# A change to a kernel

A Trainium2 kernel in raw Bass. Each change is traced through the code before it is run; then its result is given, and at the end why.

## The inputs

From the reference program:

~~~python
D_MODEL = 1024
BATCH = 1
SEQ = 512
DEPTH = 2
DEC_BATCH = 8
DEC_SEQ = 8
PAST_LEN = 2048
PAGE_SIZE = 128
N_HEADS = D_MODEL // 64
QK_NOPE = 64
QK_ROPE = 32
V_HEAD = 64
KV_LORA = D_MODEL // 4
Q_LORA = 3 * D_MODEL // 4
LATENT = KV_LORA + QK_ROPE
ROPE_THETA = 10000.0
ATTN_SCALE = (QK_NOPE + QK_ROPE) ** -0.5
Q_BLOCK = 128
D_POOL = D_MODEL
POOL_WINDOWS = (2, 4, 8, 16)
N_POOL_GROUPS = 4
POOL_GW = D_POOL // N_POOL_GROUPS
POOL_CTX = 15
D_FF = ((8 * D_MODEL // 3 + 127) // 128) * 128
CONV_W = 3
N_IN = Q_LORA + KV_LORA + QK_ROPE + D_POOL + 2 * D_MODEL
EPS = 1e-6
kernel_name = 'hybrid_pool_mla_convffn_decoder_step'
_drawn_inputs = setup_inputs
def setup_inputs(seed: int = 0) -> dict:
    key = jax.random.key(seed)
    ks = iter(list(jax.random.split(key, 32)))
    def nrm(shape, scale=1.0):
        return jax.random.normal(next(ks), shape, jnp.float32) * scale
    def gain(shape):
        return 1.0 + nrm(shape, 0.01)
    n_pages = PAST_LEN // PAGE_SIZE
    n_used = DEC_BATCH * n_pages
    n_phys = n_used + n_used // 4
    return {
        'x_prompt': nrm((BATCH, SEQ, D_MODEL)),
        'x_sample': nrm((DEC_BATCH, DEC_SEQ, D_MODEL)),
        'cache_latent': nrm((DEPTH, n_phys, PAGE_SIZE, LATENT)),
        'state_pool': nrm((DEPTH, DEC_BATCH, POOL_CTX, D_POOL)),
        'state_conv': nrm((DEPTH, DEC_BATCH, CONV_W - 1, 2 * D_FF)),
        'page_table': jax.random.permutation(next(ks), n_phys)[:n_used].reshape(DEC_BATCH, n_pages).astype(jnp.int32),
        'c_prompt': nrm((BATCH, D_MODEL)),
        'c_sample': nrm((DEC_BATCH, D_MODEL)),
        'w_ada': nrm((DEPTH, D_MODEL, 6 * D_MODEL), 0.5 * D_MODEL ** -0.5),
        'b_ada': nrm((DEPTH, 6 * D_MODEL), 0.01),
        'g_attn': gain((DEPTH, D_MODEL)),
        'w_in': nrm((DEPTH, D_MODEL, N_IN), D_MODEL ** -0.5),
        'g_q': gain((DEPTH, Q_LORA)),
        'w_uq': nrm((DEPTH, Q_LORA, N_HEADS * (QK_NOPE + QK_ROPE)), Q_LORA ** -0.5),
        'g_kv': gain((DEPTH, KV_LORA)),
        'w_uk': nrm((DEPTH, KV_LORA, N_HEADS, QK_NOPE), KV_LORA ** -0.5),
        'w_uv': nrm((DEPTH, KV_LORA, N_HEADS, V_HEAD), KV_LORA ** -0.5),
        'w_pool': nrm((DEPTH, N_POOL_GROUPS, POOL_GW, POOL_GW), POOL_GW ** -0.5),
        'pool_scale': gain((DEPTH, D_POOL)),
        'w_out': nrm((DEPTH, D_MODEL, D_MODEL), D_MODEL ** -0.5),
        'g_ffn': gain((DEPTH, D_MODEL)),
        'w_up': nrm((DEPTH, D_MODEL, 2 * D_FF), D_MODEL ** -0.5),
        'w_conv': nrm((DEPTH, CONV_W, 2 * D_FF), CONV_W ** -0.5),
        'b_conv': nrm((DEPTH, 2 * D_FF), 0.01),
        'w_down': nrm((DEPTH, D_FF, D_MODEL), D_FF ** -0.5),
        'g_final': gain((D_MODEL,)),
    }
def setup_inputs(seed=0):
    import zlib
    import numpy as np
    out = dict(_drawn_inputs(seed))
    spreads = {}
    factors = {'cache_latent': 4.098,
     'b_ada': 3.213,
     'g_attn': 5.98,
     'g_q': 27.622,
     'g_kv': 27.04,
     'pool_scale': 24.2,
     'g_ffn': 19.848,
     'b_conv': 22.733,
     'g_final': 30.28}
    for name, (base, spread) in spreads.items():
        noise = np.random.default_rng([zlib.crc32(name.encode()), seed]).standard_normal(out[name].shape)
        drawn = base * np.exp(spread * noise) if base else spread * noise
        out[name] = jnp.asarray(drawn.astype(out[name].dtype))
    for name, factor in factors.items():
        out[name] = (out[name] * factor).astype(out[name].dtype)
    return out
~~~

## The kernel

This version passes the check below. Parts that the changes do not touch are left out, as marked.

~~~python
import numpy as np
import concourse.bass as bass
from concourse import mybir
F32 = mybir.dt.float32
F32R = mybir.dt.float32r
I32 = mybir.dt.int32
ALU = mybir.AluOpType
ACT = mybir.ActivationFunctionType
AX = mybir.AxisListType
D = 1024
DEPTH = 2
TP, NB, NS = 512, 8, 8
TS = NB * NS
T = TP + TS
HT = T // 2
PAST, PAGE = 2048, 128
NPG = PAST // PAGE
NH, DN, DR, DV = 16, 64, 32, 64
# ... lines 19 to 22 left out
CTX = 15
DF = 2816
EPS = 1e-6
KD, KQ, KF = D // 128, QL // 128, DF // 128
# ... lines 27 to 31 left out
NC = 1 + NB
# ... lines 33 to 39 left out
P_GA, P_GF, P_PS, P_BA, P_GQ, P_GK, P_ALL = 0, 8, 16, 24, 72, 78, 80
class Signal:
    def __init__(self, sem, per_layer, ahead=0):
        self.sem, self.per_layer, self.ahead = sem, per_layer, ahead
    def at(self, l, k):
        return l * self.per_layer + (k + self.ahead)
def build(nc, A, O):
# ... lines 47 to 58 left out
    ident = keep("ident", [128, 128])
    ident_r = keep("ident_r", [128, 128], F32R)
    ones = keep("ones", [128, 128])
    causal = keep("causal", [128, 128])
    causal_s = keep("causal_s", [128, 2 * TS - NS])
    ramp = keep("ramp", [128, 4, 16])
    par = keep("par", [128, P_ALL])
    convp = keep("convp", [128, 2, 2 * 2 * KF])
    conv_prev = keep("conv_prev", [128, 2 * NB, 2 * KF])
# ... lines 68 to 70 left out
    cond = keep("cond", [128, KD, 32])
    g_fin = keep("g_fin", [128, KD])
    eps = keep("eps", [128, 1])
    softm = keep("softm", [128, 48])
    tab = keep("tab", [1, NB * NPG], I32)
# ... lines 76 to 78 left out
    tmp = keep("tmp", [128, 2, T])
    arena = place[0]
    def at(name, shape, off, dt=F32):
        return nc.alloc_sbuf_tensor_at(name, shape, dt, offset=off)
    B = T * 4
# ... lines 84 to 113 left out
    xs = at("xs", [128, KD, TS], cq_at + 4 * B)
# ... lines 115 to 127 left out
    rows = at("rows", [128, 17, 128], q_at)
    pool_prev = at("pool_prev", [128, NB * CTX, KD], q_at + 17 * 512)
# ... lines 130 to 165 left out
    rows_next = at("rows_next", [128, 17, 128], arena + 2 * KD * B + 2 * KF * B)
    conv_rows = at("conv_rows", [126, 7, 128], arena)
    rows_in = at("rows_in", [128, 5, D], arena)
    c_rows = at("c_rows", [NC, D], arena + 20480)
    gf_rows = at("gf_rows", [KD, 128], arena + 28672)
    yT = at("yT", [128, KD, T], arena)
    y_rows = at("y_rows", [128, 2, D], arena + KD * B)
    PS = nc.alloc_psum_tensor("PS", [128, 8, 512], F32)
    def signal(name, per_layer=0, ahead=0):
        return Signal(nc.alloc_semaphore(name), per_layer, ahead)
# ... lines 176 to 187 left out
    N_TILE = dict(qkv=10, u=8, uq=12, pool=8, g=16, uk=8, uv=4, out=8, up=44, down=8)
# ... lines 189 to 200 stand in the diff
    ada_ev, ada_T, mod_ev = signal("ada_ev", 6, 2), signal("ada_T", 6), signal("mod_ev", 6)
    cond_zero = signal("cond_zero")
    sq, sq_used = signal("sq", 2 * KD), signal("sq_used", 2 * KD, 2)
    ssum, ssum_p, root = signal("ssum", 4), signal("ssum_p", 4), signal("root", 4)
# ... lines 205 to 227 left out
    act_hi_done, act_ready = signal("act_hi_done", KF), signal("act_ready", KF, 1)
# ... lines 229 to 235 stand in the diff
        if n < 2 * KD:
# ... lines 237 to 239 left out
        return PS[:, 2 * (j % 2):2 * (j % 2) + 2, 0:HT]
# ... lines 241 to 259 stand in the diff
                    dst, landed, _ = ada_slot(l, n)
                    sp.dma_start(dst, A["w_ada"][l, 128 * k:128 * k + 128, D * r:D * r + D]).then_inc(landed.sem, 16)
                def ring_load(n):
# ... lines 263 to 266 left out
                    conditioning(l, n)
# ... lines 268 to 277 stand in the diff
                    for r, (name, n) in zip((P_GA, P_GF, P_PS, P_BA, P_GQ, P_GK), (("g_attn", 8), ("g_ffn", 8), ("pool_scale", 8), ("b_ada", 48), ("g_q", 6), ("g_kv", 2))):
                        sp.dma_start(rows[r:r + n, 0, :], A[name][bass.ds(l, 1)].rearrange("a (n p) -> (a n) p", p=128)).then_inc(par_in.sem, 16)
                    wc = A["w_conv"][bass.ds(l, 1)].rearrange("a c (n p) -> (a c n) p", p=128)
# ... lines 281 to 302 stand in the diff
                    ring_load(2 * KD + 2 * u - 3)
                def u_unit(f):
                    unit(l, U_U + f, f % 2, raw[:, f % 2].rearrange("p (k n) -> p k n", k=8),
                         A["w_in"][l, :, C_U + 128 * f:C_U + 128 * f + 128].rearrange("(k p) n -> p k n", p=128))
# ... lines 307 to 316 left out
                with sp.Fori(0, 4) as i:
                    for s in range(2):
                        dst = raw[:, s, 0:768].rearrange("p (k h n) -> p k h n", k=KQ, h=2)
# ... lines 320 to 323 left out
                with sp.Fori(0, 2) as i:
                    for s in range(2):
                        dst = raw[:, s, 0:768].rearrange("p (k h n) -> p k h n", k=KQ, h=4)
# ... lines 327 to 339 left out
                for w, u0 in ((A["w_uk"], U_UK), (A["w_uv"], U_UV)):
                    for s in range(2):
                        unit(l, u0 + s, s, raw[:, s].rearrange("p (k n) -> p k n", k=2),
                             w[bass.ds(l, 1)].rearrange("a (k p) h n -> p (a k) (h n)", p=128)[:, :, 512 * s:512 * s + 512])
                wo = A["w_out"]
                def keys_of(b):
# ... lines 346 to 351 stand in the diff
                sp.wait_ge(k_asm.sem, k_asm.at(l, NH))
# ... lines 353 to 356 left out
                sp.dma_start(wuv[:], A["w_uv"][bass.ds(l, 1)].rearrange("a (k p) h n -> p (a k) (h n)", p=128)).then_inc(wuv_in.sem, 16)
# ... lines 358 to 372 left out
                for w in range(24):
# ... lines 374 to 383 left out
                    if l + 1 < DEPTH and 2 <= w < 2 + 2 * KD:
# ... lines 385 to 389 left out
                        conditioning(l + 1, n)
                    if l + 1 < DEPTH and w == 4:
# ... lines 392 to 397 stand in the diff
                pieces = loads_before(u + 4) - loads_before(u + 2) if not isinstance(i, int) else 0
                act.wait_ge(loaded[slot].sem, 16 * (l * LOADS + loads_before(u + 2) + pieces * i))
                act.wait_ge(unit_used.sem, unit_used.at(l, u + 2 * i - 1))
                nc.scalar.activation(whi[:, slot, 0:width(u)], raw[:, slot, 0:width(u)], ACT.Copy).then_inc(hi_ready.sem, 1)
# ... lines 402 to 424 stand in the diff
            def token_root(l, k):
                act.wait_ge(ssum_p.sem, ssum_p.at(l, k + 1))
                nc.scalar.activation(softm[:, 0:5], PS[:, 6, 384:389], ACT.Sqrt, bias=eps[:, 0:1], scale=1.0 / D).then_inc(root.sem, 1)
            def high_parts(l, k, shift):
                for f in range(KD):
                    act.wait_ge(scaled.sem, scaled.at(l, KD * k + f + 1))
                    nc.scalar.activation(h_hi[:, f, 0:TP], xn[:, f % 4, 0:TP], ACT.Identity, bias=mod[:, shift + f, 0:1], scale=1.0).then_inc(affine.sem, 1)
                    if f == 3:
                        act.wait_ge(scaled_s.sem, scaled_s.at(l, k + 1))
                        nc.scalar.activation(h_hi[:, :, TP:T], xs[:], ACT.Copy).then_inc(affine_s.sem, 1)
# ... lines 435 to 444 left out
            def tile_of(t, f):
                return two(t[:, bass.ds(f, 1), :].rearrange("p a b -> p (a b)"))
            for l in range(DEPTH):
                def conditioned_rows(l, r, dst):
                    act.wait_ge(ada_used.sem, ada_used.at(l, KD * r + KD))
# ... lines 450 to 480 stand in the diff
                def to_ckv(f, s):
                    nc.scalar.activation(tile_of(ckv, f), bank_pair(s), ACT.Copy).then_inc(free["qkv"].sem, 1)
                def tile(u, evac, f):
                    act.wait_ge(unit_used.sem, unit_used.at(l, u + 1))
                    hi(l, u + 2, 0, u % 2)
# ... lines 486 to 491 stand in the diff
                act.wait_ge(kr_p.sem, kr_p.at(l, 1))
# ... lines 493 to 569 left out
                for c in range(KC):
                    for g in range(2):
                        last = nc.scalar.activation(qlat[:, c].rearrange("p b (h g) s -> p g h b s", g=2)[:, g],
# ... lines 573 to 584 left out
                def latent_output(b):
                    act.wait_ge(so_T.sem, so_T.at(l, b + 1))
                    for c in range(KC):
                        last = nc.scalar.activation(olatT[:, c, :, b, :], PS[:, 7, 256 + 128 * c:384 + 128 * c].rearrange("p (h s) -> p h s", h=NH), ACT.Copy)
# ... lines 589 to 629 left out
                def up_tile(j, s):
# ... lines 631 to 643 left out
                    prev = conv_prev[:, :, bass.ds(f, 1)].rearrange("p (b r) o -> p b (r o)", b=NB)
# ... lines 645 to 675 left out
                def down_squares(m):
                    act.wait_ge(x_down.sem, x_down.at(l, m + 1))
                    act.wait_ge(sq_used.sem, sq_used.at(l + 1, m - 1))
                    nc.scalar.activation(tmp[:, m % 2, :], x[:, m, :], ACT.Square).then_inc(sq.sem, 1)
                for w in range(22):
                    hi(l, U_DOWN + 2 + w, 0, w % 2)
                    if w == 1:
                        state_rows()
# ... lines 684 to 695 stand in the diff
                if n < 4:
# ... lines 697 to 701 left out
            act.wait_ge(lat_out.sem, lat_out.at(DEPTH, 0))
            act.wait_ge(last_out.sem, last_out.at(DEPTH, 0))
        @block.gpsimd
        def _(pool):
            pool.sem_inc(lo_ready.sem, 2)
# ... lines 707 to 739 left out
        def _(dve):
# ... lines 741 to 753 left out
            def add_squares(l, k, f, s):
                if not (isinstance(f, int) and f == 0):
                    v.drain()
                dve.wait_ge(sq.sem, sq.at(l, f + (KD * k + 1)))
                if isinstance(f, int) and f == 0:
                    v.tensor_copy(sumsq[:], tmp[:, s, :]).then_inc(sq_used.sem, 1)
                else:
                    v.tensor_tensor(sumsq[:], sumsq[:], tmp[:, s, :], ALU.add).then_inc(sq_used.sem, 1)
            def sum_squares(l):
                add_squares(l, 0, 0, 0)
                add_squares(l, 0, 1, 1)
                with dve.Fori(1, KD // 2 - 1) as i:
                    add_squares(l, 0, 2 * i, 0)
                    add_squares(l, 0, 2 * i + 1, 1)
                add_squares(l, 0, KD - 2, 0)
# ... lines 769 to 777 stand in the diff
                    c = 128 * n
                    w = min(128, T - c)
                    v.tensor_scalar(diag[:, c:c + w], ident[:, 128 - w:128], softm[:, 5 + n:6 + n], None, ALU.mult).then_inc(diag_set.sem, 1)
            def normalise(l, k, gain, shift):
                def samples(ap):
                    return ap.rearrange("p f (b s) -> p f b s", b=NB)
                def each(ap):
                    return ap.unsqueeze(3).broadcast_to([128, KD, NB, NS])
                def scale_tile(f):
                    v.scalar_tensor_tensor(xn[:, f % 4, 0:TP], x[:, f, 0:TP], gain[:, f, 0:1], PS[:, 7, :], ALU.mult, ALU.mult).then_inc(scaled.sem, 1)
# ... lines 788 to 809 stand in the diff
            def residual(l, phase, gate, u0, units, m, s):
                dve.wait_ge(unit_used.sem, unit_used.at(l, u0 + units * (m + 1)))
                xm = flat(x[:, bass.ds(m, 1), :])
                g = mod[:, bass.ds(m + gate, 1), :].rearrange("p a b -> p (a b)")
# ... lines 814 to 819 left out
            for l in range(DEPTH):
                if l == 0:
                    sum_squares(0)
                def modulation(l, r, biased=True):
                    dve.wait_ge(ada_T.sem, ada_T.at(l, r + 1))
# ... lines 825 to 831 stand in the diff
                            last = v.tensor_copy(vector[:, :, c, :], turned[:, :, 0:NC])
                    last.then_inc(mod_ev.sem, 1)
                def first_gain(l):
                    v.drain()
                    dve.wait_ge(par_ev.sem, par_ev.at(l, 1))
# ... lines 837 to 841 left out
                if l == 0:
                    modulation(l, 0, biased=False)
# ... lines 844 to 849 stand in the diff
                    o = US + b * (CTX + NS)
                    v.tensor_copy(uext[:, :, o:o + CTX], pool_prev[:, b * CTX:(b + 1) * CTX, :].rearrange("p r f -> p f r"))
                def latent_squares(src, n, dst, s0):
# ... lines 853 to 866 left out
                for g in range(1, 4):
                    v.drain()
                    last = v.tensor_tensor(two(krope[:]), PS[32 * g:32 * g + 32, 0:2, 0:HT], two(krope[:]), ALU.add)
# ... lines 870 to 876 stand in the diff
                v.tensor_tensor(tmp[0:DR, 1, :], tmp[0:DR, 1, :], rope[0:DR, 1, :], ALU.mult)
                v.tensor_tensor(krope[:], krope[:], rope[0:DR, 0, :], ALU.mult)
                v.drain()
                v.tensor_tensor(krope[:], krope[:], tmp[0:DR, 1, :], ALU.add)
                modulation(l, 3)
                dve.wait_ge(root.sem, root.at(l, 2))
# ... lines 883 to 911 left out
                def window_mean(g):
                    u = uext[:, 2 * g:2 * g + 2, :]
                    src, d = u, 1
                    for n in range(g + 1):
                        dst = win if (g - n) % 2 == 0 else win2[g]
                        v.tensor_tensor(dst[:, :, 2 * d - 1:], src[:, :, 2 * d - 1:], src[:, :, d - 1:UE - d], ALU.add)
                        v.drain()
                        src, d = dst, 2 * d
# ... lines 920 to 933 left out
# ... lines 934 to 940 stand in the diff
                    v.tensor_scalar(two(uext[:, m, 0:T]), PS[:, b:b + 2, 0:HT], par[:, P_PS + m:P_PS + m + 1], None, ALU.mult).then_inc(free["pool"].sem, 1)
                def gated_tile(m):
                    dve.wait_ge(free["g"].sem, free["g"].at(l, GATE_ORDER.index(("a", m)) + 1))
                    v.tensor_tensor(uext[:, m, 0:T], uext[:, m, 0:T], gate_a[:, m % 2, :], ALU.mult).then_inc(gated.sem, 1)
# ... lines 945 to 995 left out
                for h in range(NH):
# ... lines 997 to 1000 left out
                    if h == 3:
                        for j in range(1, 4):
                            last = v.tensor_copy(qrs[32 * j:32 * j + 32], qrs[0:DR])
# ... lines 1004 to 1114 left out
                for m in range(KD):
# ... lines 1116 to 1125 left out
                    if l + 1 == DEPTH:
                        if m == 0:
                            dve.wait_ge(cl_out.sem, cl_out.at(l, 14 * 16))
                        v.tensor_scalar(yT[:, m, :], x[:, m, :], g_fin[:, m:m + 1], None, ALU.mult).then_inc(fin_norm.sem, 1)
# ... lines 1130 to 1132 left out
            for n in range(5):
                dve.wait_ge(fin_T.sem, n + 1)
# ... lines 1135 to 1137 left out
                v.tensor_scalar(y_rows[:, n % 2, :].rearrange("p (a b) -> p a b", a=2), PS[:, b:b + 2, :], softm[:, 5 + n:6 + n], None, ALU.mult).then_inc(fin_ev.sem, 1)
        @block.tensor
        def _(pe):
            mm = nc.tensor.matmul
# ... lines 1142 to 1159 stand in the diff
            def weights(part, slot, k, m):
                return part[:, slot, m * k:m * k + m]
            def products(slot, nk, xh, xl, k0, j, first=True, last=True, m=128):
# ... lines 1163 to 1176 left out
            def first_two(l, u0, tile_ready, tiles_before, samples_ready=None):
# ... lines 1178 to 1197 left out
                    r = half_products(1, k, 1)
# ... lines 1199 to 1205 stand in the diff
                    r = mm(PS[:, 6 + half, 0:HT], ones[:], src[:, half * HT:half * HT + HT], start=True, stop=True)
                r.then_inc(ssum_p.sem, 1)
            def token_sums(l, k):
# ... lines 1209 to 1213 left out
                pe.wait_ge(sq.sem, sq.at(l, tiles))
# ... lines 1215 to 1219 left out
            def spread_inverse(l, k):
                for i, n in enumerate((4, 0, 1, 2, 3)):
                    c = 128 * n
                    pe.wait_ge(diag_set.sem, diag_set.at(l, 5 * k + i + 1))
                    out = PS[:, 7, c:c + 128] if n < 4 else PS[:, 6, 256:256 + TS]
                    mm(out, ones[:], diag[:, c:min(c + 128, T)], start=True, stop=True).then_inc(rinv_p.sem, 1)
            for l in range(DEPTH):
                def ada_step(l, n):
                    r, k = divmod(n, KD)
                    src, landed, count = ada_slot(l, n)
                    if k == 0:
                        pe.wait_ge(ada_ev.sem, ada_ev.at(l, r - 1))
                    pe.wait_ge(landed.sem, landed.at(l, 16 * count))
                    for j in range(4):
                        o = mm(PS[32 * j:32 * j + 32, 4 + r % 2, 0:256], cond[:, k, :], src[:, 256 * j:256 * j + 256],
                               start=k == 0, stop=k == KD - 1)
                    o.then_inc(ada_used.sem, 1)
                def ada_turn(l, r, src):
                    pe.wait_ge(ada_ev.sem, ada_ev.at(l, r + 1))
# ... lines 1239 to 1284 stand in the diff
                pe.wait_ge(free["qkv"].sem, free["qkv"].at(l, 7))
                pe.wait_ge(kr_in.sem, kr_in.at(l, 16))
                for r in range(2):
                    for o in (h_hi, h_lo):
                        for half in range(2):
                            for g in range(4):
                                k = 4 * r + g
                                last = mm(PS[32 * g:32 * g + 32, half, 0:HT], kr_raw[:, DR * k:DR * k + DR], o[:, k, half * HT:half * HT + HT].bitcast(F32),
                                          start=(r == 0 and o is h_hi), stop=(r == 1 and o is h_lo))
                last.then_inc(kr_p.sem, 1)
                ada_pair(6)
                ada_pair(7)
                for f in range(KD):
# ... lines 1298 to 1311 stand in the diff
                        pe.wait_ge(mod_ev.sem, mod_ev.at(l, 4))
                        over_partitions(l, sumsq, 1)
                    if f == 4:
                        pe.wait_ge(root.sem, root.at(l, 2))
                        over_partitions(l, kv_sum[:, 0, :], 2)
                ada_turn(l, 5, ada_rows)
                pe.wait_ge(root.sem, root.at(l, 3))
                pe.wait_ge(ckvn.sem, ckvn.at(l, 1))
                pe.wait_ge(mod_ev.sem, mod_ev.at(l, 6))
                for n in range(5):
# ... lines 1322 to 1328 stand in the diff
                pe.wait_ge(lat_ev.sem, lat_ev.at(l, 5))
# ... lines 1330 to 1581 left out
                for m in range(KD):
# ... lines 1583 to 1585 left out
                    for c in range(3):
# ... lines 1587 to 1592 left out
                        products(w % 2, min(8, KF - 8 * c), act_hi, act_lo, 8 * c, m % 2, first=c == 0, last=c == 2).then_inc(unit_used.sem, 1)
                        if l + 1 < DEPTH:
                            if w == 2:
                                pe.wait_ge(cl_ev.sem, cl_ev.at(l, 1))
                            if 2 <= w < 2 + 2 * KD:
                                ada_step(l + 1, w - 2)
# ... lines 1599 to 1605 stand in the diff
                b = (4, 0, 2)[n % 3]
                if n >= 3:
                    pe.wait_ge(fin_ev.sem, n - 2)
                for f in range(KD):
                    if n == 0:
                        pe.wait_ge(fin_norm.sem, f + 1)
                    o = 128 * (f % 4)
                    r = turn(PS[:, b + f // 4, o:o + 128], yT[:, f, c:c + 128], 128)
                r.then_inc(fin_T.sem, 1)
# ... lines 1615 to 1620 left out
def constants():
# ... lines 1622 to 1628 left out
    ramp = np.ones((4, 16), np.float32)
    for g, w in enumerate(WINDOWS):
        ramp[g, :15] = w / np.minimum(np.arange(15) + 1.0, w)
    return {
# ... lines 1633 to 1637 left out
        "ramp": np.tile(ramp.reshape(1, 64), (128, 1)).astype(np.float32),
        "rope": np.ascontiguousarray(rope.reshape(128, 2 * T)).astype(np.float32),
    }
def kernel(**inputs):
# ... lines 1642 to 1644 left out
    arrays, A, O = {}, {}, {}
# ... lines 1646 to 1649 left out
    for name, a in arrays.items():
        A[name.removeprefix("t_")] = nc.dram_tensor(name, a.shape, mybir.dt.from_np(a.dtype), kind="ExternalInput").ap()
    for name, shape in _OUT:
        O[name] = nc.dram_tensor("o_" + name, shape, F32, kind="ExternalOutput").ap()
# ... lines 1654 to 1656 left out
~~~

## The check

Each version is built for the chip and then run in the instruction-level simulator with its race detector on. The run must end, and the outputs must be finite and agree with the reference within bounds. A version can fail by a data race, a semaphore race, a deadlock, NaN or inf, wrong values, a read of memory that it has not written, or a refusal by the build. The simulator fills memory that was never written with NaN and refuses most reads of bytes that still belong to an earlier tile. The race detector takes semaphore waits and drains, with what follows from them, as order. Queue order serves between TensorE's matmuls and transposes, except in the row-tile case below; on another engine it does not order a compute instruction's write after an earlier compute instruction's read, whatever the distance. It also counts as data races, when nothing orders them, two engines on one PSUM bank and 32-partition quadrant, reads included; two matmuls from different row tiles of one tiling mode into one bank and quadrant; and two Pool instructions in which different Q7 cores both read or both write the same 16 partitions, the cores being counted from each operand's start partition. A wait on an engine's compute instruction covers its earlier compute instructions. Most reads of SBUF or PSUM bytes last written under another tensor's name are refused, padding included.

## Change 1, to the kernel above

~~~diff
--- before.py
+++ after.py
@@ -189,12 +189,14 @@
     full = {k: signal(f"full_{k}", N_TILE[k]) for k in ("pool", "uk", "uv")}
     free = {k: signal(f"free_{k}", n, 2) for k, n in N_TILE.items()}
     const_in, x_in, tab_in = signal("const_in"), signal("x_in"), signal("tab_in")
+    ident_in, cond_in, cond_T = signal("ident_in"), signal("cond_in"), signal("cond_T")
     eps_set, start_T, start_ev = signal("eps_set"), signal("start_T"), signal("start_ev")
     cond_ready = signal("cond_ready")
-    fin_norm, fin_T, fin_ev, fin_rinv = signal("fin_norm"), signal("fin_T"), signal("fin_ev"), signal("fin_rinv")
+    fin_norm, fin_T, fin_ev = signal("fin_norm"), signal("fin_T"), signal("fin_ev")
     y_out = [signal("y_out0"), signal("y_out1")]
-    PAR_LOADS = 13
-    par_in, rope_in = signal("par_in", 16 * PAR_LOADS), signal("rope_in", 16)
+    PAR_LOADS, STATE_LOADS = 9, 4
+    par_in, state_in, rope_in = signal("par_in", 16 * PAR_LOADS), signal("state_in", 16 * STATE_LOADS), signal("rope_in", 16)
+    state_T, state_ev = signal("state_T", 1), signal("state_ev", 1)
     par_T, par_ev, prev_T, prev_ev = signal("par_T", 1), signal("par_ev", 1), signal("prev_T", 1), signal("prev_ev", 1)
     ada_in = [signal(f"ada_in{s}", 16 if s < 16 else 16 * 8) for s in range(20)]
     ada_used = signal("ada_used", ADA)
@@ -229,7 +231,7 @@
     cl_T, cl_ev = signal("cl_T", 1), signal("cl_ev", 1)
     cl_out = signal("cl_out", 14 * 16)
     x_new, x_down = signal("x_new", 1, 1), signal("x_down", KD)
-    passed = [nc.alloc_semaphore(f"passed_{e}") for e in ("sp", "act", "dve", "pe", "pool")]
+    passed = [nc.alloc_semaphore(f"passed_{e}") for e in ("act", "dve", "pe")]
     def two(ap):
         return ap.rearrange("p (a b) -> p a b", a=2)
     def ada_slot(l, n):
@@ -241,19 +243,21 @@
     with nc.Block() as block:
         @block.sync
         def _(sp):
+            for dst, src in ((ident, "ident"), (ones, "ones")):
+                sp.dma_start(dst[:], A[src]).then_inc(ident_in.sem, 16)
+            sp.dma_start(c_rows[0:1, :], A["c_prompt"]).then_inc(cond_in.sem, 16)
+            sp.dma_start(c_rows[1:NC, :], A["c_sample"]).then_inc(cond_in.sem, 16)
+            sp.dma_start(gf_rows[:], A["g_final"].rearrange("(n p) -> n p", p=128)).then_inc(cond_in.sem, 16)
             sp.dma_start(rows_in[:, 0:4, :], A["x_prompt"][0].rearrange("(n p) d -> p n d", p=128)).then_inc(x_in.sem, 16)
             sp.dma_start(rows_in[0:TS, 4, :], A["x_sample"].rearrange("b s d -> (b s) d")).then_inc(x_in.sem, 16)
-            for dst, src in ((ident, "ident"), (ones, "ones"), (causal, "causal"), (causal_s, "causal_s")):
-                sp.dma_start(dst[:], A[src]).then_inc(const_in.sem, 16)
-            sp.dma_start(ramp[:].rearrange("p a b -> p (a b)"), A["ramp"]).then_inc(const_in.sem, 16)
-            sp.dma_start(c_rows[0:1, :], A["c_prompt"]).then_inc(const_in.sem, 16)
-            sp.dma_start(c_rows[1:NC, :], A["c_sample"]).then_inc(const_in.sem, 16)
-            sp.dma_start(gf_rows[:], A["g_final"].rearrange("(n p) -> n p", p=128)).then_inc(const_in.sem, 16)
-            sp.dma_start(tab[:], A["page_table"].rearrange("b n -> (b n)").rearrange("(o n) -> o n", o=1)).then_inc(tab_in.sem, 16)
+            def constants_in():
+                for dst, src in ((causal, "causal"), (causal_s, "causal_s")):
+                    sp.dma_start(dst[:], A[src]).then_inc(const_in.sem, 16)
+                sp.dma_start(ramp[:].rearrange("p a b -> p (a b)"), A["ramp"]).then_inc(const_in.sem, 16)
+                sp.dma_start(tab[:], A["page_table"].rearrange("b n -> (b n)").rearrange("(o n) -> o n", o=1)).then_inc(tab_in.sem, 16)
             def unit(l, u, slot, dst, src):
                 sp.wait_ge(lo_ready.sem, lo_ready.at(l, u - 1))
                 sp.dma_start(dst, src).then_inc(loaded[slot].sem, 16)
-            sp.wait_ge(tab_in.sem, 16)
             for l in range(DEPTH):
                 def conditioning(l, n):
                     r, k = divmod(n, KD)
@@ -268,10 +272,7 @@
                 def cq_unit(u):
                     unit(l, u, u % 2, raw[:, u % 2].rearrange("p (k n) -> p k n", k=8),
                          A["w_in"][l, :, 128 * u:128 * u + 128].rearrange("(k p) n -> p k n", p=128))
-                if l == 0:
-                    for n in range(2 * KD):
-                        conditioning(l, n)
-                else:
+                if l > 0:
                     cq_unit(0)
                     cq_unit(1)
                 def parameters(l, rows):
@@ -281,22 +282,26 @@
                     sp.dma_start(rows[0:88, 1, :], wc[0:88]).then_inc(par_in.sem, 16)
                     sp.dma_start(rows[0:44, 2, :], wc[88:132]).then_inc(par_in.sem, 16)
                     sp.dma_start(rows[44:88, 2, :], A["b_conv"][bass.ds(l, 1)].rearrange("a (n p) -> (a n) p", p=128)).then_inc(par_in.sem, 16)
+                def states(l, rows):
                     scv = A["state_conv"][bass.ds(l, 1)].rearrange("a b r (n p) -> (a b r n) p", p=128)
-                    sp.dma_start(rows[:, 3:8, :], scv[0:640].rearrange("(c r) p -> r c p", r=128)).then_inc(par_in.sem, 16)
-                    sp.dma_start(rows[0:64, 8, :], scv[640:704]).then_inc(par_in.sem, 16)
+                    sp.dma_start(rows[:, 3:8, :], scv[0:640].rearrange("(c r) p -> r c p", r=128)).then_inc(state_in.sem, 16)
+                    sp.dma_start(rows[0:64, 8, :], scv[640:704]).then_inc(state_in.sem, 16)
                     spl = A["state_pool"][bass.ds(l, 1)].rearrange("a b r (n p) -> (a b r n) p", p=128)
-                    sp.dma_start(rows[:, 9:16, :], spl[0:896].rearrange("(c r) p -> r c p", r=128)).then_inc(par_in.sem, 16)
-                    sp.dma_start(rows[0:64, 16, :], spl[896:960]).then_inc(par_in.sem, 16)
+                    sp.dma_start(rows[:, 9:16, :], spl[0:896].rearrange("(c r) p -> r c p", r=128)).then_inc(state_in.sem, 16)
+                    sp.dma_start(rows[0:64, 16, :], spl[896:960]).then_inc(state_in.sem, 16)
                 if l == 0:
                     parameters(0, rows)
+                    for n in range(2 * KD):
+                        conditioning(l, n)
+                        if n in (9, 12):
+                            cq_unit(n // 12)
+                    states(0, rows)
+                    constants_in()
                 else:
                     sp.wait_ge(x_new.sem, x_new.at(l, 0))
                     sp.wait_ge(prev_T.sem, prev_T.at(l, 1))
                 sp.dma_start(rope[:].rearrange("p a b -> p (a b)"), A["rope"]).then_inc(rope_in.sem, 16)
                 sp.dma_start(kr_raw[:].rearrange("p (k n) -> p k n", k=KD), A["w_in"][l, :, C_KR:C_KR + DR].rearrange("(k p) n -> p k n", p=128)).then_inc(kr_in.sem, 16)
-                if l == 0:
-                    cq_unit(0)
-                    cq_unit(1)
                 for u in range(2, U_U):
                     cq_unit(u)
                     ring_load(2 * KD + 2 * u - 4)
@@ -346,6 +351,8 @@
                     for j in range(NPG):
                         page = sp.value_load(tab[0:1, b * NPG + j:b * NPG + j + 1], min_val=0, max_val=A["cache_latent"].shape[1] - 1)
                         sp.dma_start(pages[b % 3][:, j, :], A["cache_latent"][l, bass.ds(page, 1)].rearrange("b k c -> (b k) c")).then_inc(pages_in[b % 3][j // 4].sem, 16)
+                if l == 0:
+                    sp.wait_ge(tab_in.sem, 16)
                 sp.wait_ge(unit_used.sem, unit_used.at(l, U_OUT))
                 keys_of(0)
                 sp.wait_ge(qlat_p.sem, qlat_p.at(l, 1))
@@ -392,6 +399,7 @@
                         sp.wait_ge(act_ready.sem, act_ready.at(l, KF))
                         sp.wait_ge(cl_T.sem, cl_T.at(l, 1))
                         parameters(l + 1, rows_next)
+                        states(l + 1, rows_next)
         @block.scalar
         def _(act):
             def hi(l, u, i, slot):
@@ -402,23 +410,25 @@
             for phase in ("qkv", "u", "uq", "g", "uk", "uv", "up"):
                 act.sem_inc(free[phase].sem, 2)
             act.sem_inc(ada_ev.sem, 2)
+            act.wait_ge(cond_T.sem, 1)
+            act.wait_ge(cond_zero.sem, 1)
+            nc.scalar.activation(cond[:, :, 0:NC], PS[:, 4, 0:KD * NC].rearrange("p (a b) -> p a b", a=KD), ACT.Copy)
+            nc.scalar.activation(g_fin[:], PS[:, 4, 128:128 + KD], ACT.Copy)
+            nc.scalar.activation(ident_r[:], ident[:], ACT.Copy)
+            nc.scalar.drain().then_inc(cond_ready.sem, 1)
+            def first_square(f):
+                act.wait_ge(start_ev.sem, f + 1)
+                act.wait_ge(sq_used.sem, sq_used.at(0, f - 1))
+                nc.scalar.activation(tmp[:, f % 2, :], x[:, f, :], ACT.Square).then_inc(sq.sem, 1)
             for f in range(KD):
                 act.wait_ge(start_T.sem, f + 1)
                 b = 2 * (f % 2)
                 nc.scalar.activation(x[:, f, 0:TP], PS[:, b, 0:TP], ACT.Copy)
                 nc.scalar.activation(x[:, f, TP:T], PS[:, b + 1, 0:TS], ACT.Copy).then_inc(start_ev.sem, 1)
-            act.wait_ge(start_T.sem, KD + 1)
-            act.wait_ge(cond_zero.sem, 1)
-            nc.scalar.activation(cond[:, :, 0:NC], PS[:, 4, 0:KD * NC].rearrange("p (a b) -> p a b", a=KD), ACT.Copy)
-            nc.scalar.activation(g_fin[:], PS[:, 4, 128:128 + KD], ACT.Copy)
-            nc.scalar.activation(ident_r[:], ident[:], ACT.Copy)
-            nc.scalar.drain().then_inc(cond_ready.sem, 1)
+                if f > 0:
+                    first_square(f - 1)
+            first_square(KD - 1)
             act.wait_ge(eps_set.sem, 1)
-            def norm_squares(l):
-                with act.Fori(0, KD // 2) as i:
-                    for s in range(2):
-                        act.wait_ge(sq_used.sem, sq_used.at(l, 2 * i + s - 1))
-                        nc.scalar.activation(tmp[:, s, :], x[:, bass.ds(2 * i + s, 1), :].rearrange("p a b -> p (a b)"), ACT.Square).then_inc(sq.sem, 1)
             def root_of(l, k, n):
                 act.wait_ge(ssum_p.sem, ssum_p.at(l, k + 1))
                 nc.scalar.activation(two(kv_sum[:, 1, :] if k == 2 else rinv[:]), PS[:, 6:8, 0:HT], ACT.Sqrt, bias=eps[:, 0:1], scale=1.0 / n).then_inc(root.sem, 1)
@@ -450,31 +460,30 @@
                     if r > 0 or l > 0:
                         act.wait_ge(ada_T.sem, ada_T.at(l, r))
                     nc.scalar.activation(dst[:], PS[:, 4 + r % 2, 0:256], ACT.Copy).then_inc(ada_ev.sem, 1)
+                def parameter_columns(l, a):
+                    act.wait_ge(par_T.sem, par_T.at(l, 1))
+                    nc.scalar.activation(par[:], PS[:, a, 0:P_ALL], ACT.Copy)
+                    nc.scalar.activation(convp[:].rearrange("p a b -> p (a b)"), PS[:, a, 80:256], ACT.Copy).then_inc(par_ev.sem, 1)
+                def state_columns(l, a, b, c):
+                    act.wait_ge(state_T.sem, state_T.at(l, 1))
+                    cp = conv_prev[:].rearrange("p a b -> p (a b)")
+                    nc.scalar.activation(cp[:, 0:512], PS[:, b, :], ACT.Copy)
+                    nc.scalar.activation(cp[:, 512:704], PS[:, a, c:c + 192], ACT.Copy).then_inc(state_ev.sem, 1)
+                def pool_columns(l):
+                    act.wait_ge(prev_T.sem, prev_T.at(l, 1))
+                    pp = pool_prev[:].rearrange("p a b -> p (a b)")
+                    nc.scalar.activation(pp[:, 0:512], PS[:, 4, :], ACT.Copy)
+                    nc.scalar.activation(pp[:, 512:960], PS[:, 5, 0:448], ACT.Copy).then_inc(prev_ev.sem, 1)
                 if l == 0:
-                    norm_squares(0)
-                token_root(l, 0)
-                if l == 0:
+                    parameter_columns(0, 0)
                     conditioned_rows(l, 0, ada_rows)
+                    token_root(l, 0)
+                    hi(l, 0, 0, 0)
+                    hi(l, 1, 0, 1)
                     conditioned_rows(l, 1, ada_rows)
                 else:
-                    hi(l, 0, 0, 0)
-                    hi(l, 1, 0, 1)
-                def parameter_columns(l, a, b):
-                    act.wait_ge(par_T.sem, par_T.at(l, 1))
-                    nc.scalar.activation(par[:], PS[:, a, 0:P_ALL], ACT.Copy)
-                    nc.scalar.activation(convp[:].rearrange("p a b -> p (a b)"), PS[:, a, 80:256], ACT.Copy)
-                    cp = conv_prev[:].rearrange("p a b -> p (a b)")
-                    nc.scalar.activation(cp[:, 0:512], PS[:, b, :], ACT.Copy)
-                    nc.scalar.activation(cp[:, 512:704], PS[:, a, 256:448], ACT.Copy).then_inc(par_ev.sem, 1)
-                if l == 0:
-                    parameter_columns(0, 0, 1)
-                act.wait_ge(prev_T.sem, prev_T.at(l, 1))
-                pp = pool_prev[:].rearrange("p a b -> p (a b)")
-                nc.scalar.activation(pp[:, 0:512], PS[:, 4, :], ACT.Copy)
-                nc.scalar.activation(pp[:, 512:960], PS[:, 5, 0:448], ACT.Copy).then_inc(prev_ev.sem, 1)
-                if l == 0:
-                    hi(l, 0, 0, 0)
-                    hi(l, 1, 0, 1)
+                    token_root(l, 0)
+                    pool_columns(l)
                 high_parts(l, 0, 0)
                 def to_cq(f, s):
                     nc.scalar.activation(tile_of(cq, f), bank_pair(s), ACT.Copy).then_inc(free["qkv"].sem, 1)
@@ -486,6 +495,9 @@
                     evac(f, u % 2)
                 for u in range(6):
                     tile(U_CQ + u, to_cq, u)
+                    if l == 0 and u == 1:
+                        pool_columns(l)
+                        state_columns(l, 6, 7, 0)
                 conditioned_rows(l, 2, ada_rows)
                 for u in range(2):
                     tile(U_KV + u, to_ckv, u)
@@ -684,12 +696,16 @@
                     if l + 1 < DEPTH and w in (10, 18):
                         conditioned_rows(l + 1, w // 10 - (w == 10), next_rows)
                     if l + 1 < DEPTH and w == 20:
-                        parameter_columns(l + 1, 5, 7)
+                        parameter_columns(l + 1, 5)
+                        state_columns(l + 1, 5, 7, 256)
                     if w >= 3 and w % 3 == 0:
                         down_squares(w // 3 - 1)
+                if l + 1 < DEPTH:
+                    hi(l + 1, 0, 0, 0)
+                    hi(l + 1, 1, 0, 1)
                 down_squares(KD - 1)
                 act.wait_ge(cl_out.sem, cl_out.at(l, 14 * 16))
-                act.sem_inc(passed[1], 1)
+                act.sem_inc(passed[0], 1)
             token_root(DEPTH, 0)
             for n in range(5):
                 act.wait_ge(fin_ev.sem, n + 1)
@@ -769,9 +785,8 @@
                 v.drain().then_inc(ssum.sem, 1)
             def inverse_tokens(l, k, per_token=False):
                 dve.wait_ge(root.sem, root.at(l, k + 1))
-                last = v.reciprocal(softm[:, 5:10], softm[:, 0:5])
+                v.reciprocal(softm[:, 5:10], softm[:, 0:5])
                 if per_token:
-                    last.then_inc(fin_rinv.sem, 1)
                     return
                 v.drain()
                 for n in (4, 0, 1, 2, 3):
@@ -788,22 +803,24 @@
                 def low_part(f):
                     dve.wait_ge(affine.sem, affine.at(l, KD * k + f + 1))
                     v.scalar_tensor_tensor(h_lo[:, f, 0:TP], xn[:, f % 4, 0:TP], mod[:, shift + f, 0:1], h_hi[:, f, 0:TP].bitcast(F32), ALU.add, ALU.subtract).then_inc(h_tile.sem, 1)
-                v.tensor_tensor(samples(xs[:]), samples(x[:, :, TP:T]), each(gain[:, :, 1:NC]), ALU.mult)
-                v.drain()
                 dve.wait_ge(rinv_p.sem, rinv_p.at(l, 5 * k + 5))
                 scale_tile(0)
                 scale_tile(1)
                 low_part(0)
                 scale_tile(2)
                 low_part(1)
+                v.tensor_tensor(samples(xs[:]), samples(x[:, :, TP:T]), each(gain[:, :, 1:NC]), ALU.mult)
+                scale_tile(3)
+                v.drain()
                 v.tensor_tensor(xs[:], xs[:], PS[:, 6, 256:256 + TS].unsqueeze(1).broadcast_to([128, KD, TS]), ALU.mult)
-                scale_tile(3)
+                low_part(2)
                 v.drain()
                 v.tensor_tensor(samples(xs[:]), samples(xs[:]), each(mod[:, shift:shift + KD, 1:NC]), ALU.add).then_inc(scaled_s.sem, 1)
-                low_part(2)
+                scale_tile(4)
+                low_part(3)
                 dve.wait_ge(affine_s.sem, affine_s.at(l, k + 1))
                 v.tensor_tensor(h_lo[:, :, TP:T], xs[:], h_hi[:, :, TP:T].bitcast(F32), ALU.subtract).then_inc(h_samples.sem, 1)
-                for f in range(3, KD):
+                for f in range(4, KD):
                     if f + 1 < KD:
                         scale_tile(f + 1)
                     low_part(f)
@@ -825,7 +842,7 @@
                     vector = mod[:, KD * r:KD * r + KD, :].rearrange("p (j c) n -> p j c n", c=2)
                     bias = par[:, P_BA + KD * r:P_BA + KD * r + KD].rearrange("p (j c) -> p j c", c=2)
                     for c in range(2):
-                        turned = PS[:, 6, 128 * c:128 * c + 128].rearrange("p (j n) -> p j n", j=4)
+                        turned = PS[:, 4 if l == 0 and r < 2 else 6, 128 * c:128 * c + 128].rearrange("p (j n) -> p j n", j=4)
                         if biased:
                             last = v.tensor_tensor(vector[:, :, c, :], turned[:, :, 0:NC], bias[:, :, c].unsqueeze(2).broadcast_to([128, 4, NC]), ALU.add)
                         else:
@@ -844,6 +861,8 @@
                     modulation(l, 1, biased=False)
                     first_gain(0)
                 normalise(l, 0, gain1, 0)
+                if l == 0:
+                    dve.wait_ge(const_in.sem, 16 * 3)
                 dve.wait_ge(prev_ev.sem, prev_ev.at(l, 1))
                 v.memset(uext[:, :, 0:CTX], 0.0)
                 for b in range(NB):
@@ -870,7 +889,7 @@
                 last.then_inc(free["qkv"].sem, 2)
                 v.drain()
                 dve.wait_ge(rope_in.sem, rope_in.at(l, 16))
-                dve.sem_inc(passed[2], 1)
+                dve.sem_inc(passed[1], 1)
                 half_turn = [(j + 16) % 32 for j in range(32)]
                 v.stream_shuffle(tmp[0:DR, 1, :], krope[:], mask=half_turn)
                 v.drain()
@@ -934,7 +953,7 @@
                     v.drain().then_inc(y_ready.sem, 1)
                 window_mean(0)
                 dve.wait_ge(free["uq"].sem, free["uq"].at(l, 12))
-                dve.sem_inc(passed[2], 1)
+                dve.sem_inc(passed[1], 1)
                 def pool_tile(m):
                     dve.wait_ge(full["pool"].sem, full["pool"].at(l, m + 1))
                     b = 4 + 2 * (m % 2)
@@ -1142,18 +1161,18 @@
             pe.sem_inc(unit_used.sem, 2)
             def turn(out, src, k):
                 return nc.tensor.transpose(out, src, ident[0:k, 0:k])
+            pe.wait_ge(ident_in.sem, 32)
+            pe.wait_ge(cond_in.sem, 48)
+            for f in range(KD):
+                turn(PS[:, 4, NC * f:NC * f + NC], c_rows[:, 128 * f:128 * f + 128], NC)
+            turn(PS[:, 4, 128:128 + KD], gf_rows[:], KD).then_inc(cond_T.sem, 1)
             pe.wait_ge(x_in.sem, 32)
-            pe.wait_ge(const_in.sem, 16 * 8)
             for f in range(KD):
                 if f >= 2:
                     pe.wait_ge(start_ev.sem, f - 1)
                 for n in range(4):
                     turn(PS[:, 2 * (f % 2), 128 * n:128 * n + 128], rows_in[:, n, 128 * f:128 * f + 128], 128)
                 turn(PS[:, 2 * (f % 2) + 1, 0:TS], rows_in[0:TS, 4, 128 * f:128 * f + 128], TS).then_inc(start_T.sem, 1)
-            for f in range(KD):
-                turn(PS[:, 4, NC * f:NC * f + NC], c_rows[:, 128 * f:128 * f + 128], NC)
-            turn(PS[:, 4, 128:128 + KD], gf_rows[:], KD).then_inc(start_T.sem, 1)
-            pe.wait_ge(start_ev.sem, KD)
             pe.wait_ge(cond_ready.sem, 1)
             def use(l, u):
                 pe.wait_ge(lo_ready.sem, lo_ready.at(l, u + 1))
@@ -1199,7 +1218,7 @@
                 r.then_inc(unit_used.sem, 1)
             def banks_free_of(l, phase, but=0):
                 pe.wait_ge(free[phase].sem, free[phase].at(l, N_TILE[phase] - but))
-                pe.sem_inc(passed[3], 1)
+                pe.sem_inc(passed[2], 1)
             def over_partitions(l, src, k):
                 pe.wait_ge(ssum.sem, ssum.at(l, k + 1))
                 for half in range(2):
@@ -1239,46 +1258,58 @@
                     if r > 0 or l > 0:
                         pe.wait_ge(mod_ev.sem, mod_ev.at(l, r))
                     for c in range(2):
-                        o = turn(PS[:, 6, 128 * c:128 * c + 128], src[:, 128 * c:128 * c + 128], 128)
+                        o = turn(PS[:, 4 if l == 0 and r < 2 else 6, 128 * c:128 * c + 128], src[:, 128 * c:128 * c + 128], 128)
                     o.then_inc(ada_T.sem, 1)
-                def turn_parameters(l, rows, a, b):
+                def turn_parameters(l, rows, a):
                     pe.wait_ge(par_in.sem, par_in.at(l, 16 * PAR_LOADS))
                     turn(PS[:, a, 0:80], rows[0:80, 0, :], 80)
                     turn(PS[:, a, 80:168], rows[0:88, 1, :], 88)
-                    turn(PS[:, a, 168:256], rows[0:88, 2, :], 88)
+                    turn(PS[:, a, 168:256], rows[0:88, 2, :], 88).then_inc(par_T.sem, 1)
+                def turn_states(l, rows, a, b, c0):
+                    pe.wait_ge(state_in.sem, state_in.at(l, 16 * STATE_LOADS))
                     for c in range(4):
                         turn(PS[:, b, 128 * c:128 * c + 128], rows[:, 3 + c, :], 128)
-                    turn(PS[:, a, 256:384], rows[:, 7, :], 128)
-                    turn(PS[:, a, 384:448], rows[0:64, 8, :], 64).then_inc(par_T.sem, 1)
+                    turn(PS[:, a, c0:c0 + 128], rows[:, 7, :], 128)
+                    turn(PS[:, a, c0 + 128:c0 + 192], rows[0:64, 8, :], 64).then_inc(state_T.sem, 1)
+                def turn_pool(l, prev):
+                    pe.wait_ge(state_in.sem, state_in.at(l, 16 * STATE_LOADS))
+                    for c in range(7):
+                        turn(PS[:, 4 + c // 4, 128 * (c % 4):128 * (c % 4) + 128], prev[:, 9 + c, :], 128)
+                    turn(PS[:, 5, 384:448], prev[0:64, 16, :], 64).then_inc(prev_T.sem, 1)
                 if l == 0:
-                    for n in range(12):
+                    pe.wait_ge(start_ev.sem, KD)
+                    turn_parameters(l, rows, 0)
+                    for n in range(KD):
                         ada_step(l, n)
                     token_sums(l, 0)
-                    pe.wait_ge(root.sem, root.at(l, 1))
+                    for n in range(KD, 12):
+                        ada_step(l, n)
                     ada_turn(l, 0, ada_rows)
+                    spread_inverse(l, 0)
                     for n in range(12, 2 * KD):
                         ada_step(l, n)
-                    turn_parameters(l, rows, 0, 1)
                     ada_turn(l, 1, ada_rows)
                     pe.wait_ge(mod_ev.sem, mod_ev.at(l, 2))
-                    pe.sem_inc(passed[3], 1)
+                    pe.sem_inc(passed[2], 1)
                 else:
                     token_sums(l, 0)
-                prev = rows if l == 0 else rows_next
-                for c in range(7):
-                    turn(PS[:, 4 + c // 4, 128 * (c % 4):128 * (c % 4) + 128], prev[:, 9 + c, :], 128)
-                turn(PS[:, 5, 384:448], prev[0:64, 16, :], 64).then_inc(prev_T.sem, 1)
-                spread_inverse(l, 0)
+                    turn_pool(l, rows_next)
+                    spread_inverse(l, 0)
                 pe.wait_ge(par_ev.sem, par_ev.at(l, 1))
                 def ada_pair(i):
                     ada_step(l, 2 * KD + 2 * i)
                     ada_step(l, 2 * KD + 2 * i + 1)
                 first_two(l, U_CQ, h_tile, 0, h_samples)
-                pe.wait_ge(prev_ev.sem, prev_ev.at(l, 1))
+                if l == 0:
+                    turn_pool(l, rows)
+                    turn_states(l, rows, 6, 7, 0)
                 for u in range(2, 8):
                     use(l, U_CQ + u)
                     pe.wait_ge(free["qkv"].sem, free["qkv"].at(l, u - 1))
                     products(u % 2, KD, h_hi, h_lo, 0, u % 2).then_inc(unit_used.sem, 1)
+                    if u == 2:
+                        pe.wait_ge(prev_ev.sem, prev_ev.at(l, 1))
+                        pe.wait_ge(state_ev.sem, state_ev.at(l, 1))
                     if u == 7:
                         ada_turn(l, 2, ada_rows)
                     ada_pair(u - 2)
@@ -1298,14 +1329,14 @@
                     use(l, U_U + f)
                     if f < 2:
                         pe.wait_ge(free["qkv"].sem, free["qkv"].at(l, 8 + 2 * f))
-                        pe.sem_inc(passed[3], 1)
+                        pe.sem_inc(passed[2], 1)
                     pe.wait_ge(free["u"].sem, free["u"].at(l, f - 1))
                     products(f % 2, KD, h_hi, h_lo, 0, f + 1).then_inc(unit_used.sem, 1)
                     if f == 1:
                         ada_turn(l, 3, ada_rows)
                     if f == 5:
                         pe.wait_ge(root.sem, root.at(l, 3))
-                        pe.sem_inc(passed[3], 1)
+                        pe.sem_inc(passed[2], 1)
                         ada_turn(l, 4, ada_rows)
                     ada_pair(8 + f)
                     if f == 3:
@@ -1322,7 +1353,7 @@
                     m = 128 if n < 4 else TS
                     if n >= 2:
                         pe.wait_ge(lat_ev.sem, lat_ev.at(l, n - 1))
-                        pe.sem_inc(passed[3], 1)
+                        pe.sem_inc(passed[2], 1)
                     for c in range(KC):
                         turn(PS[0:m, 4 + n % 2, 128 * c:128 * c + 128], ckv[:, c, 128 * n:128 * n + m], 128)
                     turn(PS[0:m, 4 + n % 2, KVL:LAT], krope[:, 128 * n:128 * n + m], DR).then_inc(lat_T.sem, 1)
@@ -1599,7 +1630,8 @@
                             if w in (11, 19):
                                 ada_turn(l + 1, w // 19, next_rows)
                             if w == 20:
-                                turn_parameters(l + 1, rows_next, 5, 7)
+                                turn_parameters(l + 1, rows_next, 5)
+                                turn_states(l + 1, rows_next, 5, 7, 256)
             token_sums(DEPTH, 0)
             for n in range(5):
                 c = min(128 * n, T - 128)
~~~

### Trace

1. The hunks in order.
- Signals: adds `ident_in`, `cond_in`, `cond_T`, `state_in` (64 a layer), `state_T`, `state_ev`; `PAR_LOADS` goes from 13 to 9; `fin_rinv` is removed.
- `passed` shrinks to act, dve, pe, and is renumbered.
- SP start: loads are split over new semaphores; `causal`, `causal_s`, `ramp`, `tab` move into `constants_in()`; the `tab_in` wait moves to before `keys_of(0)`.
- SP layer 0: parameters, conditioning with `cq_unit`, states, constants.
- ACT start: the bank 4 copies come first; squares are interleaved with the `x` copies.
- ACT layer start: the copies are split into three helpers and reordered; `hi(l + 1, 0/1)` moves to the end of the layer.
- DVE: `normalise` reordered; `modulation` reads bank 4 for l=0, r<2; a `const_in` wait is added.
- PE: bank 4 turns first; `ada_turn` to bank 4; `turn_states` and `turn_pool` split off; `spread_inverse` moved up; the `prev_ev` wait moved.

2. Counts. `parameters` issues 6+3 = 9 DMAs and `states` 4. `ident_in` reaches 32, `cond_in` 48, `const_in` 48 = `16 * 3`. `n // 12` gives units 0 and 1 for n = 9, 12. `state_T` and `state_ev` rise once a layer. Each semaphore is waited on at its full count, which the Trainium skill, DMA: Bandwidth & Descriptors, requires for landed data. The counts agree.

3. Start. ACT copies bank 4 after `cond_T` ≥ 1, while the `x` turns write banks 0 to 3. The `ada_step` writes to bank 4 follow `pe.wait_ge(cond_ready.sem, 1)`. `first_square(f)` waits on `start_ev` ≥ f+1 and `sq_used.at(0, f - 1)` = f+1 (ahead 2), the same values as `norm_squares`: 1 at f=0, 8 at f=7. `ident` is read on ACT after `cond_T`, which follows `ident_in`. All ordered.

4. `turn_parameters(l, rows, 0)` writes bank 0 after `start_ev` ≥ 8. ACT copies it after `par_T`, and `first_two` follows `par_ev`. Closed.

5. Banks 4 and 5, layer 0. Steps n=0..7 write bank 4, and ACT copies it after `ada_used` 8. `ada_turn(0)` writes bank 4 after `ada_ev.at(0, 1)` = 3, the increment of that copy. DVE reads after `ada_T` 1. Steps 8..15 write bank 5 meanwhile. `ada_turn(1)` waits on `ada_ev` 4 and `mod_ev` 1 before writing bank 4. `turn_pool` writes banks 4 and 5 after `mod_ev` 2 and `ada_ev` 4. Both banks are free by then.

6. Does `spread_inverse` collide with ACT on bank 6? `token_root` reads `PS[:, 6, 384:389]` and raises `root`; `diag_set` comes from DVE after `root`. The wait in `spread_inverse` carries that order. Its position also needs `inverse_tokens` to stand before `modulation(l, 1)` on DVE, because `ada_T` 2 now comes after `spread_inverse`. The call site is left out. It is not among the printed lines between `modulation(l, 0)` (843) and `modulation(l, 1)` (844), where line 843 is unseen; that line is where the call would have to stand. The printed lines do not show a deadlock.

7. `turn_states(l, rows, 6, 7, 0)` writes banks 6 and 7 after `first_two`. DVE reads bank 7 in `scale_tile` and bank 6 in the `xs` product. Both precede `low_part(7)` on DVE, whose `h_tile` increment `first_two` is handed; a wait on it covers the earlier DVE reads. The body of `first_two` is left out. ACT copies banks 6 and 7 in `state_columns`, and PE waits on `state_ev` at u=2, before `ada_turn(l, 2)` writes bank 6. For l=0 `state_ev` 1 arrives after tile u=1 on ACT, which of PE's units needs only 0 and 1. For l=1 it came at w=20. No cycle appears.

8. The moved `prev_ev` wait. It now stands after `products` at u=2, which writes `bank_pair(0)`, banks 0 and 1, and before `ada_pair(0)`, which writes bank 4. Still in time. DVE waits on `prev_ev` after `normalise`, so in layer 0 `h_tile` does not depend on it.

9. `normalise`, run in DVE order: scale0, scale1, low0, scale2, low1, xs product, scale3, drain, xs×PS6, low2, drain, xs+shift, scale4, low3, wait `affine_s`, samples, then f=4: scale5, low4; f=5: scale6, low5; f=6: scale7, low6; low7. `scale_tile(f)` writes `xn[:, f % 4]`, so scale4 overwrites slot 0, last read by low0 on DVE and by ACT. Two drains stand after low0, and low0's `affine` wait covers ACT. scale5 overwrites slot 1, read by low1, before the first drain. scale6 overwrites slot 2, read by low2, before the second drain. Those three close.

10. scale7 overwrites slot 3, read by low3. Does anything order them? low3 now stands after the second drain. Between low3 and scale7 DVE waits on `affine_s` 1, `affine` 5 and `affine` 6. A chain has to start from low3 itself or from a DVE instruction issued after it.
- `affine_s` follows `scaled_s`, raised by xs+shift, which precedes low3.
- `affine` 5 follows `scaled` 5, raised by scale4, which precedes low3.
- `affine` 6 follows `scaled` 6, raised by scale5, which is issued after low3.
The wait for `affine` 6 is in low5. The loop order is scale5, low4, scale6, low5, scale7, so that wait precedes scale7. ACT's wait on scale5 covers low3, so the overwrite is ordered.

11. The `xs` product moved. It writes `xs`, and the drain precedes the next `xs` step. `gain` is now first read by scale0 rather than by the product; the drain removed stood between the product and the `rinv_p` wait. That drain also ordered `first_gain`'s DVE writes of `gain1` before scale0 reads `gain[:, 0, 0:1]`. Before, the product itself read `gain` ahead of that drain, so `first_gain` or its caller had to order its writes already; its tail is left out. The writes of `mod` by `modulation` are covered by the drain in `first_gain`, which follows `modulation`. One difference remains: `rinv_p` 5 no longer follows `mod_ev` 2, but the DVE queue holds that drain.

12. `const_in`. DVE waits on it directly. PE lost its wait on the three constants. Any PE, ACT or Pool reader of `causal` in attention comes after DVE signals later in the layer, such as `free["qkv"]`, which follow the wait. `ones` is covered on PE by `ident_in`. Pool's printed code shows no constant read.

13. `hi(l + 1, 0/1)` waits on `unit_used.at(1, -1)` and `at(1, 0)`, both met by the last down units, and on SP's `cq_unit(0/1)`, issued first in layer 1 after `lo_ready`. The last down unit needs `hi` calls issued earlier, and `down_squares(7)` is not needed by SP before those loads as printed. Every `passed` index in the diff is 0 to 2.

14. Weighing. Every printed wait count agrees, and each new PSUM use has a closing wait. The riskiest new access is `turn_states` into banks 6 and 7 in layer 0, closed by the `h_tile` wait through `first_two` and by `pe.wait_ge(state_ev.sem, ...)` at u=2. The remaining risk is a race or deadlock in left-out lines. The forecast is a pass.

Verdict before the run: it passes the check (chance of passing: 66 in 100).

### Result

The version failed with a data race.

~~~text
PsumBankConflict: PSUM bank conflict (core 0): Activation READ(PS) and the earlier PE WRITE(PS) both use PSUM bank 5, partitions 0-31, and nothing orders them: the earlier instruction is PE instruction #7272 and engine Activation is only synchronized with PE instructions through #7267.
Prior Instruction I-16562 :  PE Matmult out=[dt.float32@PS_set+2816:[[4096, 128], [1, 128]]] in=[dt.float32@ident_53_set:[[128, 128], [1, 128]], dt.float32@rows_next_150_set+896:[[2176, 128], [1, 128]]] start_tensor_calc=True stop_tensor_calc=True is_transpose=True tile_size=(128, 128) tile_position=(0, 0) 
Current Instruction I-6155 : ACT Activation wait:S[par_T]>=2 out=[dt.float32@par_59_set:[[80, 128], [1, 80]]] in=[dt.float32@PS_set+2560:[[4096, 128], [1, 80]], 0, 1, 0] func=ActivationFunctionType.Copy 
~~~

## Trying a fix

The reader is ACT's copy of `PS[:, 5, 0:P_ALL]` (offset 2560) into `par`, waiting only for `par_T` >= 2. The writer is PE #7272: 2816 = 5*512+256 and 896 = 7*128, so it is `turn(PS[:, a, c0:c0 + 128], rows[:, 7, :])` of `turn_states(l + 1, rows_next, 5, 7, 256)`. The change moved `par_T` from the last of these turns to the third parameter turn, #7267; four bank 7 turns follow, then #7272 into bank 5. Disjoint columns do not help: a bank and quadrant is shared. ACT must wait for `state_T` before both `par` and `convp` copies, which restores the old order without making PE wait. Layer 0 needs no such wait: its parameters use bank 0, its states banks 6 and 7.

~~~diff
--- before.py
+++ after.py
@@ -697,4 +697,5 @@
                         conditioned_rows(l + 1, w // 10 - (w == 10), next_rows)
                     if l + 1 < DEPTH and w == 20:
+                        act.wait_ge(state_T.sem, state_T.at(l + 1, 1))
                         parameter_columns(l + 1, 5)
                         state_columns(l + 1, 5, 7, 256)
~~~

`state_T.at(1, 1)` is 2, reached by the last state turn, so both PE writes to bank 5 precede every ACT copy. PE reaches that turn without needing those copies, and the state loads were issued at w == 4, so no cycle appears. The later bank 5 and 7 writes follow `token_sums`, which waits for squares issued after the copies. What remains is a hidden fault in the new end of layer, the reordered `normalise` or the removed `fin_rinv`. Chance of passing: 77 in 100.

The patched version passed the check.

The run confirms that the added wait removes the race and that nothing else fails the check; the patched version was not run on a chip. The patch cures the fault. It gives up the overlap of the layer 1 parameter copies with the state turns. That the later writes of bank 5 come after the copies rests on left-out lines; the printed code alone does not show it. "ACT must wait for `state_T`" is too strong: a PE wait on `par_ev` before the bank 5 state turns orders the pair too. No other printed place needs mending.

## Why change 1 failed

The rule comes from the check and the Trainium skill, PSUM — Partial Sum Buffer: two engines may not use one bank and quadrant unordered, even at disjoint columns. A chip is harmed when the two overlap: the page reports `PSUM_COLLISION`, status 1004, and wrong data for colliding reads. Before the change, `par_T` sat on the last turn into the shared bank, so ACT began only after every write.

The trace in hindsight. No step checked the bank arguments in the last PE hunk, the `w == 20` calls. Step 1 wrote only "`turn_states` and `turn_pool` split off". Steps 4 and 7 checked the layer 0 arguments, where the two helpers share no bank. For the other call site step 7 said only "For l=1 it came at w=20", a question of count and cycle, and left the banks unchecked.

The printed arguments, 5 in `turn_parameters` and 5 again in `turn_states`, with only `state_in` waited on between them, show the conflict. Step 14's "each new PSUM use has a closing wait" was therefore false, and so was its placing of the remaining risk in left-out lines. The patched version adds the closing wait on ACT's side.

Step 6 is also wrong on a side point. The line it calls "unseen" is printed and is `modulation(l, 0, biased=False)`, directly followed by `modulation(l, 1, biased=False)`, so no call stands between them. Nor would the call have to stand there: a place before `modulation(l, 0, biased=False)`, in left-out lines, meets the same need.

To carry over. When a helper that fills PSUM is split and its semaphore increment moves earlier, substitute the bank arguments at every call site. Check whether TensorE still writes that bank and 32-partition quadrant after the increment, with nothing to order those writes against another engine's reads, disjoint columns included.
